# A change to a kernel

A Trainium2 kernel in Tile. Each change is traced through the code before it is run; then its result is given, and at the end why.

## The inputs

From the reference program:

~~~python
D_MODEL = 1024
BATCH = 1
SEQ = 256
DEPTH = 2
N_MIXERS = 2
N_POOL_GROUPS = 4
POOL_GROUP = D_MODEL // N_POOL_GROUPS
POOL_WINDOWS = (2, 4, 8, 16)
N_HEADS = 16
QK_NOPE = 64
QK_ROPE = 32
V_HEAD = 64
Q_LORA = D_MODEL // 4
KV_LORA = D_MODEL // 8
ROPE_THETA = 10000.0
D_FF = 11 * D_MODEL // 4
Q_BLOCK = 128
EPS = 1e-6
N_MOD = 9
N_POOL_LAYERS = (DEPTH + 1) // 2
N_MLA_LAYERS = DEPTH // 2
ATTN_SCALE = (QK_NOPE + QK_ROPE) ** -0.5
kernel_name = "hybrid_pool_mla_macaron_encoder"
_drawn_inputs = setup_inputs
def setup_inputs(seed: int = 0) -> dict:
    key = jax.random.key(seed)
    ks = jax.random.split(key, 20)
    n = jax.random.normal
    f32 = jnp.float32
    return {
        "x": n(ks[0], (BATCH, SEQ, D_MODEL), f32),
        "c": n(ks[1], (BATCH, D_MODEL), f32),
        "ada_w": n(ks[2], (DEPTH, D_MODEL, N_MOD * D_MODEL), f32) * (0.5 * D_MODEL ** -0.5),
        "ada_b": n(ks[3], (DEPTH, N_MOD * D_MODEL), f32) * 0.01,
        "norm_g": 1.0 + 0.05 * n(ks[4], (DEPTH, 6, D_MODEL), f32),
        "ffn_w_in": n(ks[5], (DEPTH, 2, D_MODEL, 2 * D_FF), f32) * D_MODEL ** -0.5,
        "ffn_w_out": n(ks[6], (DEPTH, 2, D_FF, D_MODEL), f32) * D_FF ** -0.5,
        "pool_w": n(ks[7], (N_POOL_LAYERS, N_POOL_GROUPS, POOL_GROUP, POOL_GROUP), f32) * POOL_GROUP ** -0.5,
        "pool_b": n(ks[8], (N_POOL_LAYERS, N_POOL_GROUPS, POOL_GROUP), f32) * 0.01,
        "pool_scale": 1.0 + 0.05 * n(ks[9], (N_POOL_LAYERS, D_MODEL), f32),
        "mla_w_in": n(ks[10], (N_MLA_LAYERS, D_MODEL, Q_LORA + KV_LORA + QK_ROPE), f32) * D_MODEL ** -0.5,
        "mla_q_norm": 1.0 + 0.05 * n(ks[11], (N_MLA_LAYERS, Q_LORA), f32),
        "mla_kv_norm": 1.0 + 0.05 * n(ks[12], (N_MLA_LAYERS, KV_LORA), f32),
        "mla_w_uq": n(ks[13], (N_MLA_LAYERS, Q_LORA, N_HEADS, QK_NOPE + QK_ROPE), f32) * Q_LORA ** -0.5,
        "mla_w_uk": n(ks[14], (N_MLA_LAYERS, KV_LORA, N_HEADS, QK_NOPE), f32) * KV_LORA ** -0.5,
        "mla_w_uv": n(ks[15], (N_MLA_LAYERS, KV_LORA, N_HEADS, V_HEAD), f32) * KV_LORA ** -0.5,
        "mla_w_o": n(ks[16], (N_MLA_LAYERS, N_HEADS * V_HEAD, D_MODEL), f32) * (N_HEADS * V_HEAD) ** -0.5,
    }
def setup_inputs(seed=0):
    import zlib
    import numpy as np
    out = dict(_drawn_inputs(seed))
    spreads = {}
    factors = {'pool_b': 4.215, 'mla_q_norm': 5.6}
    for name, (base, spread) in spreads.items():
        noise = np.random.default_rng([zlib.crc32(name.encode()), seed]).standard_normal(out[name].shape)
        drawn = base * np.exp(spread * noise) if base else spread * noise
        out[name] = __import__('jax').numpy.asarray(drawn.astype(out[name].dtype))
    for name, factor in factors.items():
        out[name] = (out[name] * factor).astype(out[name].dtype)
    return out
~~~

## The kernel

This version passes the check below. Parts that the changes do not touch are left out, as marked.

~~~python
import math
from contextlib import ExitStack
import numpy as np
import concourse.bass as bass
import concourse.tile as tile
from concourse import mybir
from concourse.masks import make_identity
from concourse._compat import with_exitstack
F32 = mybir.dt.float32
F32R = mybir.dt.float32r
AF = mybir.ActivationFunctionType
ALU = mybir.AluOpType
AX = mybir.AxisListType
P = 128
D = 1024
S = 256
NT = S // P
KD = D // P
DFF = 2816
CW = 256
# ... lines 21 to 23 left out
HEADS = 16
NG = 4
GW = D // NG
# ... lines 27 to 32 left out
def kernel_body(
# ... lines 34 to 53 left out
    qtab: bass.AP,
    ktab: bass.AP,
    out: bass.AP,
):
    nc = tc.nc
    PSUM = bass.MemoryType.PSUM
    cpool = ctx.enter_context(tc.tile_pool(name="const", bufs=1))
    hlp = ctx.enter_context(tc.tile_pool(name="hl", bufs=N_HL))
    rawp = ctx.enter_context(tc.tile_pool(name="raw", bufs=N_RAW))
    rowp = ctx.enter_context(tc.tile_pool(name="row", bufs=2))
    smallp = ctx.enter_context(tc.tile_pool(name="small", bufs=2))
    statp = ctx.enter_context(tc.tile_pool(name="stat", bufs=4))
    psum = ctx.enter_context(tc.tile_pool(name="psum", bufs=2, space=PSUM))
# ... lines 67 to 69 left out
        return rawp.tile([P, 2048], F32, tag="raw", name=name)
    def tr_tile(name):
        return psum.tile([P, 512], F32, tag="tr", name=name)
    def acc_tile(t, name):
        return [psum.tile([P, 512], F32, tag=f"acc{t}{hf}", name=f"{name}_{hf}", bufs=1) for hf in range(2)]
    def hT_tile(t, part, name):
        return rowp.tile([P, KD, P], F32R, tag=f"hT{part}{t}", name=name, bufs=1)
# ... lines 77 to 83 left out
    def warm(n, tag, bufs):
        scratch = psum.tile([P, 512], F32, tag=tag, name="warm", bufs=bufs)
        def more(n):
            for _ in range(n):
                nc.tensor.matmul(scratch[:, 0:P], lhsT=ident, rhs=ident, start=True, stop=True)
        more(n)
        return more
    c_col = cpool.tile([P, KD], F32, name="c_col")
    nc.sync.dma_start(c_col, c_in.rearrange("o (p k) -> p (o k)", k=KD))
    xt = [rowp.tile([P, D], F32, tag=f"x{t}", name=f"x{t}", bufs=1) for t in range(NT)]
    def load_x(t):
        nc.sync.dma_start(xt[t], x_in[0, t * P : (t + 1) * P, :])
    ident = cpool.tile([P, P], F32, name="ident")
    make_identity(nc, ident)
    ones = cpool.tile([P, P], F32, name="ones")
    nc.vector.memset(ones, 1.0)
    mhalf = cpool.tile([P, 1], F32, name="mhalf")
    nc.vector.memset(mhalf, -0.5)
    sc = cpool.tile([P, KD], F32, name="sc")
    nc.scalar.activation(sc, c_col, AF.Silu)
    cols = cpool.tile([P, 96 + 144 + 3], F32, name="cols")
# ... lines 105 to 107 left out
    def load_columns(parts, base):
        rows = rowp.tile([P, 512], F32, tag="bc", name="rows", bufs=4)[:, :P]
# ... lines 110 to 130 left out
    class Bulk:
        def __init__(self):
# ... lines 133 to 137 left out
            self.after = []
        def add(self, key, load, high, low):
            self.tasks.append((key, load, high, low))
# ... lines 141 to 161 left out
        def high(self, key):
            i = self.index(key)
            self.advance()
            assert i < self.loaded
            self.high_to(i)
        def high_part(self, key, a, b):
            assert self.tasks[self.highs][0] == key or a > 0
            self.advance()
            assert self.index(key) < self.loaded
            self.tasks[self.index(key)][2](a, b)
            if a == 0:
                self.highs += 1
        def low_part(self, key, a, b, last):
            i = self.index(key)
            self.tasks[i][3](a, b)
            if last:
                assert i == self.done
                self.done += 1
                self.advance()
        def until(self, key):
            i = self.index(key)
            while self.done <= i:
                self.step()
# ... lines 185 to 188 left out
        def finish_pe(self, n=99):
            self.after += [f() for f in self.fin[:n]]
            self.fin = self.fin[n:]
        def finish(self, n=99):
            self.finish_pe(n)
            for f in self.after:
                f()
            self.after = []
    bulk = Bulk()
    def split_work(name, st, put, width=2048):
        def high(lo_=0, hi_=width):
            if lo_ == 0:
                st.append(hl_tile(f"{name}H"))
            nc.scalar.copy(st[1][:, lo_:hi_], st[0][:, lo_:hi_])
# ... lines 203 to 210 left out
        return high, low
    mods = {}
    held = {}
    def ada_vector(layer, m, finish, hold=None, prefetch=None):
        st = {}
        wv = ada_w[layer].rearrange("(p k) n -> p k n", k=KD)
        def load(q):
            def go():
# ... lines 219 to 221 left out
                nc.sync.dma_start(
                    raw.rearrange("p (k n) -> p k n", k=2), wv[:, 2 * q : 2 * q + 2, m * D : (m + 1) * D]
# ... lines 224 to 226 left out
        def compute(q):
            def go(j0=0, j1=2):
                rv = st[q].rearrange("p (k n) -> p k n", k=2)
                if q == 0 and j0 == 0:
                    st["acc"] = rowp.tile([P, D], F32, tag="acc", name=f"aacc{layer}{m}", bufs=3)
# ... lines 232 to 234 left out
                if q == 3 and j1 == 2:
                    if hold is None:
                        bulk.fin += finish.parts(acc) if hasattr(finish, "parts") else [lambda: finish(acc)]
                    else:
                        held[hold] = lambda *banks: finish(acc, *banks)
            return go
        return [(("ada", layer, m, q), load(q), None, compute(q)) for q in range(4)]
    def ada_half(layer, m, hf, accs, pieces=(1, 1)):
        st = {}
        wv = ada_w[layer].rearrange("(p k) n -> p k n", k=KD)
        c0 = m * D + hf * 512
# ... lines 246 to 254 left out
        def compute(q):
            def go():
                rv = st.pop(q).rearrange("p (k n) -> p k n", k=4)
                if m not in accs:
                    accs[m] = rowp.tile([P, D], F32, tag="acc", name=f"aacc{layer}{m}", bufs=3)
# ... lines 260 to 271 left out
    def finish_cols(layer, m, js=range(KD)):
        def go(acc):
# ... lines 274 to 283 left out
            if (layer, m) not in mods:
                mods[layer, m] = cpool.tile([P, KD], F32, name=f"mod{layer}{m}")
            col = mods[layer, m][:, j0 : j0 + n]
            b = C_B + layer * 72 + m * KD + j0
            def after():
# ... lines 289 to 292 left out
            return after
        return go
    def shift_scale(layer, sub, hold=False):
        pieces = []
        for m in (3 * sub, 3 * sub + 1):
            pieces += ada_vector(layer, m, finish_cols(layer, m), (layer, m) if hold else None)
        return pieces
    def reduce_held(layer, m):
        return held.pop((layer, m))()
    def gate(layer, sub, hold=None):
        m = 3 * sub + 2
        rows = []
        def prefetch():
            for hf in range(2):
                for ap in (
                    ada_b[layer : layer + 1, m * D + hf * 512 : m * D + (hf + 1) * 512],
                    norm_g[layer, 2 * sub + 1 : 2 * sub + 2, hf * 512 : (hf + 1) * 512],
                ):
                    r = rowp.tile([P, 512], F32, tag="bc", name="bc", bufs=4)
                    nc.sync.dma_start(r, ap.to_broadcast([P, 512]))
                    rows.append(r)
        def half(acc, dst, hf, ps):
            nc.tensor.matmul(ps, lhsT=ones, rhs=acc[:, hf * 512 : (hf + 1) * 512], start=True, stop=True)
            def after():
# ... lines 317 to 321 left out
            return after
        def row_tile():
            mods[layer, m] = rowp.tile([P, D], F32, tag="G", name=f"G{layer}{sub}", bufs=1)
            return mods[layer, m]
        def finish(acc, banks):
            dst = row_tile()
            afters = [half(acc, dst, hf, banks[hf]) for hf in range(2)]
            def after(halves):
                for hf in halves:
                    afters[hf]()
            return after
# ... lines 333 to 347 left out
    def sumsq_half(ss, src, hf, scale):
        junk = rowp.tile([P, 512], mybir.dt.bfloat16, tag="junk", name="junk", bufs=1)
# ... lines 350 to 357 left out
    def post_norm(t, y, weight, G, early=(0, 1), ss=None):
        tmp = rowp.tile([P, D], F32, tag="xr", name=f"tmp{t}")
# ... lines 360 to 385 left out
    def pre_scale(t, r):
        xr = rowp.tile([P, D], F32, tag="xr", name=f"xr{t}")
        nc.scalar.activation(xr[:, 0:512], xt[t][:, 0:512], AF.Copy, scale=r)
        nc.vector.tensor_scalar(xr[:, 512:1024], xt[t][:, 512:1024], r, None, op0=ALU.mult)
        return xr
    def turn_half(t, hf, xr, ps=None):
        ps = tr_tile(f"ps_h{t}{hf}") if ps is None else ps
        for j in range(4):
            kk = hf * 4 + j
            nc.tensor.transpose(ps[:, j * P : (j + 1) * P], xr[:, kk * P : (kk + 1) * P], ident)
        return ps
    def mod_half(t, hf, ps, hT, layer, sub, on_act):
        A, B = mods[layer, 3 * sub + 1], mods[layer, 3 * sub]
        hh, hl = hT
        pv = ps.rearrange("p (j q) -> p j q", j=4)
        h = rowp.tile([P, 512], F32, tag="hs", name=f"hs{t}{hf}", bufs=4)
# ... lines 402 to 415 left out
        def high():
            if on_act:
                nc.vector.tensor_copy(hh[:, bsl, :], hv)
            else:
                nc.scalar.copy(hh[:, bsl, :], hv)
        def low():
            nc.vector.tensor_sub(hl[:, bsl, :], hv, hh[:, bsl, :].bitcast(F32))
        return high, low, h
    nop = lambda *a: None
    def new_hT(t):
        return hT_tile(t, "H", f"hTH{t}"), hT_tile(t, "L", f"hTL{t}")
    def pre(t, xr, layer, sub, mid=nop):
        hT = new_hT(t)
        h0, l0, _ = mod_half(t, 0, turn_half(t, 0, xr), hT, layer, sub, True)
        h1, l1, _ = mod_half(t, 1, turn_half(t, 1, xr), hT, layer, sub, False)
        mid()
        h0()
        h1()
        l0()
        l1()
        return hT
    class FFN:
# ... lines 438 to 492 left out
        def need_in(self, c, q):
            bulk.until(("wi", self.layer, self.fi, c, q))
        def high_in(self, c, q):
            bulk.high(("wi", self.layer, self.fi, c, q))
        def high_out(self, c):
            bulk.high(("wo", self.layer, self.fi, c))
        def need_out(self, c):
            bulk.until(("wo", self.layer, self.fi, c))
        def mm_in(self, ps, c, t, hT, ks):
            hh, hl = hT
# ... lines 503 to 505 left out
        def act(self, ps, c, t):
            sil = smallp.tile([P, CW], F32, tag="sil", name=f"sil{c}{t}")
            nc.scalar.activation(sil, ps[:, 0:CW], AF.Silu)
            g = smallp.tile([P, CW], F32, tag="g", name=f"g{c}{t}")
            nc.vector.tensor_mul(g, ps[:, CW : 2 * CW], sil)
            self.st[c, t] = g
        def inn(self, c, t, hT, mid=nop):
            ps = psum.tile([P, 512], F32, tag="in", name=f"in{c}{t}")
            self.mm_in(ps, c, t, hT, range(4))
            mid()
            self.mm_in(ps, c, t, hT, range(4, KD))
            return ps
        def tr(self, c, t):
# ... lines 519 to 522 left out
            gh = smallp.tile([P, 2, P], F32R, tag="gH", name=f"gH{c}{t}", bufs=3)
            gl = smallp.tile([P, 2, P], F32R, tag="gL", name=f"gL{c}{t}", bufs=3)
            split(gh, gl, ps[:, 0 : 2 * P].rearrange("p (a q) -> p a q", a=2))
            self.st[c, t] = (gh, gl)
        def outt(self, c, t, mid=nop):
            if t not in self.acc:
                self.acc[t] = acc_tile(t, f"acc{t}")
# ... lines 530 to 540 left out
            for i, (lhs, rhs, a, hf, f, l) in enumerate(parts):
                if i == 6:
                    mid()
# ... lines 544 to 546 left out
        def head(self, hT0, chain1):
            c1 = chain1()
            self.need_in(0, 1)
            ps = self.inn(0, 0, hT0)
# ... lines 551 to 557 left out
            bulk.low_part(wo0, 0, 1024, False)
            next(c1)
            bulk.low_part(wo0, 1024, 2048, True)
            ps = self.inn(1, 0, hT0)
            self.tr(0, 0)
            hT1 = next(c1)
# ... lines 564 to 566 left out
            ps = self.inn(0, 1, hT1, lambda: self.tr(1, 0))
# ... lines 568 to 570 left out
            ps = self.inn(1, 1, hT1)
# ... lines 572 to 575 left out
            return hT1
        def head_first(self, hT, h0, halves):
            pss = {}
            for c in range(3):
                if c > 0:
                    a = acc_tile(c - 1, f"first{c}")
                for t in range(NT):
# ... lines 583 to 588 left out
                    if c == 1:
                        self.mm_in(pss[c, t], c, t, hT[t], range(4))
                    next(halves)
            def rest(c, t):
                if c == 0:
                    hh, hl = hT[t]
# ... lines 595 to 601 left out
                else:
                    self.mm_in(pss[c, t], c, t, hT[t], range(4, KD))
# ... lines 604 to 612 left out
            self.act(pss[1, 0], 1, 0)
            self.need_out(0)
            rest(1, 1)
            self.tr(0, 1)
            self.act(pss[1, 1], 1, 1)
            rest(2, 0)
            self.tr(1, 0)
            self.act(pss[2, 0], 2, 0)
            self.need_out(1)
            self.outt(0, 0)
            self.tr(1, 1)
            rest(2, 1)
            self.act(pss[2, 1], 2, 1)
            self.need_in(3, 0)
            self.outt(1, 0)
            self.tr(2, 0)
            self.need_in(3, 1)
            self.outt(0, 1)
            self.outt(1, 1)
            self.pend_tr, self.pend_out = [(2, 1)], [(2, 0)]
        def unit(self, c, t, hT):
            summed = len(bulk.fin)
            ps = self.inn(c, t, hT)
            if t == 0:
                self.need_in(c + 1, 1)
                bulk.soft(1)
            else:
                self.need_out(c)
                bulk.soft(1)
            self.act(ps, c, t)
            self.tr(*self.pend_tr[0])
            self.pend_out.append(self.pend_tr.pop(0))
            self.pend_tr.append((c, t))
            if len(self.pend_out) > 1:
                self.outt(*self.pend_out.pop(0))
            bulk.finish(min(summed, 1))
        def body(self, c0, hT):
# ... lines 650 to 656 stand in the diff
            self.unit(c10, 0, hT[0])
            while len(self.pend_out) > 1:
                self.outt(*self.pend_out.pop(0))
            ps = self.inn(c9, 1, hT[1])
            self.need_out(c10)
            self.tr(c10, 0)
            self.act(ps, c9, 1)
            bulk.finish()
            self.outt(c9, 0)
            self.outt(c10, 0)
            next_weights()
            self.tr(c9, 1)
            ps = self.inn(c10, 1, hT[1])
# ... lines 670 to 675 stand in the diff
            self.outt(c9, 1, lambda: self.tr(c10, 1))
            if nxt is not None:
                bulk.high_part(nxt, 1024, 2048)
            res = pre0(xr)
            self.outt(c10, 1)
            return res
    pool_st = {}
    def pool_task():
        st = []
        def load():
            raw = raw_tile("pw")
            nc.sync.dma_start(
                raw.rearrange("p (k n) -> p k n", n=GW), pool_w[0].rearrange("g (a p) n -> p (g a) n", p=P)
            )
            st.append(raw)
        def put(h, lo):
            pool_st["w"] = (h.rearrange("p (k n) -> p k n", k=KD), lo.rearrange("p (k n) -> p k n", k=KD))
        bulk.add(("pw",), load, *split_work("pw", st, put))
    def pool_consts():
        mx = hl_tile("mix", F32)
        nc.sync.dma_start(mx.rearrange("p (a n) -> p a n", a=NT), mix.rearrange("(a p) n -> p a n", p=P))
        bs = hl_tile("poolbs", F32)
        nc.sync.dma_start(bs[0:1, 0:D], pool_b[0:1].rearrange("l g n -> l (g n)"))
        nc.sync.dma_start(bs[:, D : 2 * D], pool_scale[0:1, :].to_broadcast([P, D]))
        pool_st.update(mix=mx.rearrange("p (a g n) -> p a g n", a=NT, g=NG), bs=bs, z=hl_tile("poolz", F32))
    def pool_map(t, hT):
        hh, hl = hT
        wh, wl = pool_st["w"]
        z = pool_st["z"][:, t * D : (t + 1) * D]
        copies = []
        for hf in range(2):
            ps = psum.tile([P, 512], F32, tag="in", name=f"z{t}{hf}")
            for g in range(2):
                for a in range(2):
                    k = hf * 4 + g * 2 + a
                    mm3(
# ... lines 712 to 717 left out
    def pool_bias(t):
        acc = acc_tile(t, f"accp{t}")
# ... lines 720 to 728 left out
    def pool_mix(acc, t, tt, groups=range(NG)):
        for g in groups:
            nc.tensor.matmul(
                acc[g // 2][:, (g % 2) * GW : (g % 2 + 1) * GW],
                lhsT=pool_st["mix"][:, tt, g, t * P : (t + 1) * P],
                rhs=pool_st["z"][:, tt * D + g * GW : tt * D + (g + 1) * GW],
                start=False,
                stop=tt == NT - 1 and g % 2 == 1,
            )
    def pool_scale_rows(t, acc, halves=(0, 1)):
        if "y" not in pool_st:
            pool_st["y"] = hl_tile("pooly", F32)
        y = pool_st["y"][:, t * D : (t + 1) * D]
        for hf in halves:
            sl = slice(hf * 512, (hf + 1) * 512)
            nc.vector.tensor_mul(y[:, sl], acc[hf], pool_st["bs"][:, D + hf * 512 : D + (hf + 1) * 512])
        return [y[:, 0:512], y[:, 512:1024]]
    mla = {}
    def mla_tasks():
# ... lines 748 to 756 left out
        for q in range(2):
            add(
                f"mwi{q}",
                lambda raw, q=q: nc.sync.dma_start(
                    raw[:, :n_in].rearrange("p (k n) -> p k n", k=4), wv[:, 4 * q : 4 * q + 4, :]
                ),
                n_in,
                lambda h, lo, q=q: mla.__setitem__(
                    ("win", q),
                    (
                        h[:, :n_in].rearrange("p (k n) -> p k n", k=4),
                        lo[:, :n_in].rearrange("p (k n) -> p k n", k=4),
                    ),
                ),
            )
        def fill_ukv(raw):
            nc.sync.dma_start(raw[:, 0:1024], mla_w_uk)
            nc.sync.dma_start(raw[:, 1024:2048], mla_w_uv)
        add("mukv", fill_ukv, 2048, lambda h, lo: mla.__setitem__("ukv", (h, lo)))
        for q in range(2):
            add(
                f"muq{q}",
                lambda raw, q=q: nc.sync.dma_start(raw, mla_w_uq[q * P : (q + 1) * P, :]),
                2048,
                lambda h, lo, q=q: mla.__setitem__(("uq", q), (h, lo)),
            )
        wov = mla_w_o.rearrange("(j p) d -> p j d", p=P)
        for q in range(4):
            add(
                f"mwo{q}",
                lambda raw, q=q: nc.sync.dma_start(
                    raw.rearrange("p (j d) -> p j d", j=2), wov[:, 2 * q : 2 * q + 2, :]
                ),
                2048,
                lambda h, lo, q=q: mla.__setitem__(
                    ("wo", q), (h.rearrange("p (j d) -> p j d", j=2), lo.rearrange("p (j d) -> p j d", j=2))
# ... lines 793 to 807 stand in the diff
    def mla_latents_sq(t, ps):
        junk = rowp.tile([P, 512], mybir.dt.bfloat16, tag="junk", name="junk", bufs=1)
        ss = statp.tile([P, 2], F32, tag="ss", name="ss")
        nc.scalar.activation(junk[:, :QL], ps[:, :QL], AF.Square, scale=QL**-0.5, accum_out=ss[:, 0:1])
        nc.scalar.activation(junk[:, :KVL], ps[:, QL : QL + KVL], AF.Square, scale=KVL**-0.5, accum_out=ss[:, 1:2])
        cn = rowp.tile([P, 512], F32, tag="hs", name=f"cn{t}", bufs=4)
        kr = statp.tile([P, 64], F32, tag="kr", name="kr", bufs=2)
        nc.vector.tensor_mul(kr, ps[:, QL + KVL : WIN_COLS], mla["ktab"][:, t, :])
        nc.vector.tensor_add(
            cn[:, QL + KVL : 512].rearrange("p (r n) -> p r n", r=4),
            kr[:, 0:32].unsqueeze(1).to_broadcast([P, 4, 32]),
            kr[:, 32:64].unsqueeze(1).to_broadcast([P, 4, 32]),
        )
        return ss, cn
    def mla_latents_norm(t, ps, ss, cn):
        ms = statp.tile([P, 2], F32, tag="ms2", name="ms2")
        nc.vector.tensor_scalar(ms, ss, EPS, None, op0=ALU.add)
        r = statp.tile([P, 2], F32, tag="r2", name="r2")
        nc.gpsimd.tensor_tensor(r, ms, mhalf.to_broadcast([P, 2]), op=ALU.pow)
        def scale():
            nc.vector.tensor_scalar(cn[:, :QL], ps[:, :QL], r[:, 0:1], None, op0=ALU.mult)
            nc.scalar.activation(cn[:, QL : QL + KVL], ps[:, QL : QL + KVL], AF.Copy, scale=r[:, 1:2])
        return scale
    def mla_latT(t, cn):
        if t == 0:
            lats = [rowp.tile([P, D], F32R, tag="acc", name=f"latT{i}", bufs=3) for i in range(2)]
            mla["latT"] = lats
        lq, lk = mla["latT"]
        ts = slice(t * P, (t + 1) * P)
        cqh = lq[:, 0:512].rearrange("p (k q) -> p k q", k=2)
        cql = lq[:, 512:1024].rearrange("p (k q) -> p k q", k=2)
        ckh, ckl = lk[:, 0:256], lk[:, 256:512]
        krh, krl = lk[:, 512:768], lk[:, 768:1024]
        pt = tr_tile(f"ps_lat{t}")
        for j in (2, 3, 0, 1):
            nc.tensor.transpose(pt[:, j * P : (j + 1) * P], cn[:, j * P : (j + 1) * P], ident)
        cs = rowp.tile([P, 512], F32, tag="hs", name=f"cs{t}", bufs=4)
        nc.vector.tensor_mul(
            cs[:, : 3 * P].rearrange("p (j q) -> p j q", j=3),
            pt[:, : 3 * P].rearrange("p (j q) -> p j q", j=3),
            cols[:, C_Q : C_Q + 3].unsqueeze(2).to_broadcast([P, 3, P]),
        )
        split(ckh[:, ts], ckl[:, ts], cs[:, 2 * P : 3 * P])
        split(krh[:, ts], krl[:, ts], pt[:, 3 * P :])
        split(cqh[:, :, ts], cql[:, :, ts], cs[:, : 2 * P].rearrange("p (k q) -> p k q", k=2))
        mla.update(cq=(cqh, cql), ck=(ckh, ckl), kr=(krh, krl))
    def mla_values(t):
        ckh, ckl = mla["ck"]
        uh, ul = mla["ukv"]
        ts = slice(t * P, (t + 1) * P)
        v = rowp.tile([P, D], F32, tag=f"hTH{t}", name=f"v{t}", bufs=1)
        mla["v", t] = v
        copies = []
        pss = acc_tile(1, f"v{t}")
# ... lines 862 to 869 left out
    def preload(func):
        t = statp.tile([P, 1], F32, tag="preload", name="preload")
        nc.scalar.activation(t, mhalf, func)
    def mla_heads(during):
        cqh, cql = mla["cq"]
        ckh, ckl = mla["ck"]
        uh, ul = mla["ukv"]
        kt = [
            rowp.tile([P, KD, P], F32R, tag=f"hTL{s}", name=f"kT{s}", bufs=1)
# ... lines 879 to 882 left out
        def rotary_keys(s):
            for x, kr_x in enumerate(mla["kr"]):
                nc.vector.tensor_copy(kt[s][64:128, 0, x, :], kr_x[64:128, :].bitcast(F32))
                nc.scalar.copy(kt[s][0:64, 1, x, :], kr_x[0:64, :].bitcast(F32))
        oTh = hl_tile("oTH").rearrange("p (j q) -> p j q", j=KD)
        oTl = hl_tile("oTL").rearrange("p (j q) -> p j q", j=KD)
        mla["o"] = (oTh, oTl)
        accs = {}
        st = {}
        LATE = HEADS - 3
        def att(i, h):
            if i not in accs:
                accs[i] = acc_tile(i, f"att{i}")
            return accs[i][h % 2]
        def pe_k(h):
            pr = h // 2
            ps = tr_tile(f"ps_k{pr}")
            wsl = slice(pr * P, (pr + 1) * P)
            mm3(ps[:, :S], uh[:, wsl], ul[:, wsl], ckh, ckl, True, True)
            st["k", pr] = ps
        def k_high(h):
            pr, s = h // 2, (h // 2) % 2
            for o in range(2):
                b = slice(o * 64, o * 64 + 64)
                nc.scalar.copy(kt[s][b, o, 0, :], st["k", pr][b, :S])
        def k_low(h):
            pr, s = h // 2, (h // 2) % 2
            ps = st.pop(("k", pr))
            for o in range(2):
                b = slice(o * 64, o * 64 + 64)
                nc.vector.tensor_sub(kt[s][b, o, 1, :], ps[b, :S], kt[s][b, o, 0, :].bitcast(F32))
        def pe_q(h):
            ps = tr_tile(f"ps_q{h}")
            wsl = slice(h * P, (h + 1) * P)
            for k in range(2):
                wh, wl = mla["uq", k]
                mm3(ps[:, :S], wh[:, wsl], wl[:, wsl], cqh[:, k, :], cql[:, k, :], k == 0, k == 1)
# ... lines 920 to 926 stand in the diff
            nc.scalar.copy(qh, st["q", h])
            st["qh", h] = qh
        def q_low(h):
            ql = smallp.tile([P, S], F32R, tag="gL", name=f"ql{h}", bufs=3)
            nc.vector.tensor_sub(ql, st["q", h], st["qh", h].bitcast(F32))
            st["q", h] = (st.pop(("qh", h)), ql)
        def pe_s(h):
            s = (h // 2) % 2
            qh, ql = st.pop(("q", h))
            ps = psum.tile([P, 512], F32, tag="in", name=f"s{h}")
            for t in range(NT):
                ts = slice(t * P, (t + 1) * P)
                mm3(
                    ps[:, t * S : (t + 1) * S], qh[:, ts], ql[:, ts], kt[s][:, h % 2, 0, :], kt[s][:, h % 2, 1, :],
                    True, True,
                )
            st["s", h] = ps
        def s_max(h):
            nm = statp.tile([P, 2], F32, tag="nm", name=f"nm{h}")
            nc.vector.reduce_max(nm, st["s", h].rearrange("p (t k) -> p t k", t=2), axis=AX.X, negate=True)
# ... lines 947 to 953 stand in the diff
                    p[:, t * S : (t + 1) * S], ps[:, t * S : (t + 1) * S], AF.Exp, bias=nm[:, t : t + 1],
                    accum_out=sm[:, t : t + 1],
                )
            st["p", h] = (p, sm)
        def p_norm(h):
            p, sm = st["p", h]
            rs = statp.tile([P, 2], F32, tag="rs", name=f"rs{h}")
            nc.vector.reciprocal(rs, sm)
            nc.scalar.activation(p[:, 0:S], p[:, 0:S], AF.Copy, scale=rs[:, 0:1])
            nc.vector.tensor_scalar(p[:, S : 2 * S], p[:, S : 2 * S], rs[:, 1:2], None, op0=ALU.mult)
            st["p", h] = p
        def pe_pt(h):
            p = st.pop(("p", h))
            ps = att(0, h) if h < LATE else tr_tile(f"pt{h}")
            pv = ps.rearrange("p (k q) -> p k q", k=2)
            for kk in range(2):
                for t in range(NT):
                    nc.tensor.transpose(
                        pv[:, kk, t * P : (t + 1) * P], p[:, t * S + kk * P : t * S + (kk + 1) * P], ident
                    )
            st["pt", h] = ps
        def pt_copy(h):
            pT = rowp.tile([P, 2, S], F32, tag="xr", name=f"pT{h}")
            nc.scalar.copy(pT, st.pop(("pt", h)).rearrange("p (k q) -> p k q", k=2))
            st["pT", h] = pT
        def pe_pv(h):
            pT = st.pop(("pT", h))
            pr = h // 2
            ps = att(1, h)[:, 0:S] if h < LATE else psum.tile([P, 512], F32, tag="in", name=f"pv{h}")[:, 0:S]
            for kk in range(2):
                nc.tensor.matmul(
                    ps, lhsT=mla["v", kk][:, pr * P : (pr + 1) * P], rhs=pT[:, kk, :], start=kk == 0, stop=kk == 1
                )
            st["o", h] = ps
        def o_high(h):
            b = slice((h % 2) * 64, (h % 2) * 64 + 64)
# ... lines 990 to 993 left out
        def on(i, lag, f):
            if 0 <= i - lag < HEADS:
                f(i - lag)
        even = lambda f: (lambda h: f(h) if h % 2 == 0 else None)
        for i in range(HEADS + 7):
# ... lines 999 to 1017 left out
    def mla_out(t, acc, js):
        oTh, oTl = mla["o"]
        ts = slice(t * P, (t + 1) * P)
        for j in js:
            wh, wl = mla["wo", j // 2]
# ... lines 1023 to 1032 left out
                        start=f,
                        stop=l,
                    )
    f0, f2, f3, f5 = FFN(0, 0), FFN(0, 1), FFN(1, 0), FFN(1, 1)
    accs = {}
    first = ada_half(0, 0, 0, accs) + ada_half(0, 1, 0, accs, (1, 2))
    with_load = lambda t, f: (t[0], lambda: (t[1](), f()), *t[2:])
    first[1] = with_load(first[1], lambda: load_x(0))
    first[2] = with_load(first[2], lambda: load_x(1))
    h01, h11 = ada_half(0, 0, 1, accs), ada_half(0, 1, 1, accs, (1, 2))
    first += [f0.task_in_whole(0, 0), h01[0], f0.task_in(1, 0), h01[1], *h11, f0.task_in_whole(2, 0)]
    ss1 = shift_scale(0, 1)
    first += [f0.task_in(0, 1), ss1[0], f0.task_in(1, 1), ss1[1], f0.task_in(2, 1), f0.task_out(0)]
    first += [ss1[2], f0.task_out(1), ss1[3], f0.task_in(3, 0), f0.task_in(3, 1)]
    for t_ in first:
        bulk.add(*t_)
    ss2 = shift_scale(0, 2, True)
    f0.plan(ss1[4:] + gate(0, 0) + ss2[:4] + gate(0, 1, hold="pool") + ss2[4:6], first_chunk=4, extra_out=2)
    pool_task()
    for t_ in ss2[6:]:
        bulk.add(*t_)
    f2.plan(gate(0, 2) + shift_scale(1, 0) + shift_scale(1, 1))
    f3.plan(gate(1, 0) + shift_scale(1, 2) + gate(1, 1, hold="mla"))
    mla_tasks()
    f5.plan(gate(1, 2))
    def first_rstd(t):
        s2 = statp.tile([P, 2], F32, tag="ss", name="s2")
        for hf in range(2):
            sumsq_half(s2, xt[t][:, hf * 512 : (hf + 1) * 512], hf, 1.0 / 32.0)
        return s2
    def chain1_of(y, weight, G, layer, sub, ss=None):
        def gen():
            r = post_norm(1, y, weight, G, ss=ss)
            yield
            s2 = post_add(1, y, r, G)
            yield
            xr = pre_xr(1, s2)
# ... lines 1070 to 1080 stand in the diff
            lambda acc: post(0, acc, 0.5, G()),
            lambda xr: pre(0, xr, nlayer, nsub),
            lambda s2: pre_xr(0, s2),
# ... lines 1084 to 1089 stand in the diff
    turn_b()
    bulk.finish_pe()
    s20 = first_rstd(0)
    xr0 = pre_xr(0, s20)
    bulk.until(("adah", 1, 0, 0))
    bulk.finish()
    s21 = first_rstd(1)
    xr1 = pre_xr(1, s21)
    hT = [new_hT(0), new_hT(1)]
    turned = [turn_half(0, 0, xr0)]
    warm(6, "acc11", 1)
    turned += [turn_half(1, 0, xr1, psum.tile([P, 512], F32, tag="acc10", name="ps_h10", bufs=1))]
    warm(4, "acc11", 1)
    bulk.until(("adah", 1, 0, 1))
    bulk.finish()
    parts = [mod_half(t, 0, ps, hT[t], 0, 0, t == 1) for t, ps in enumerate(turned)]
    def first_halves():
        bulk.until(("adah", 0, 1, 0))
        yield
        for high, low, _ in parts:
            high()
            low()
        bulk.until(("wi", 0, 0, 1, 0))
        yield
        bulk.until(("adah", 0, 1, 1))
        bulk.finish()
        late = [turn_half(0, 1, xr0)]
        yield
        yield
        bulk.until(("adah", 1, 1, 1))
        f0.high_in(0, 1)
        bulk.finish()
        late += [turn_half(1, 1, xr1)]
        late = [mod_half(t, 1, ps, hT[t], 0, 0, t == 0) for t, ps in enumerate(late)]
        for high, _, _ in late:
            high()
        for _, low, _ in late:
# ... lines 1127 to 1129 left out
    f0.head_first(hT, [p[2] for p in parts], first_halves())
    turn_late = load_columns_late()
    f0.unit(3, 0, hT[0])
    f0.unit(3, 1, hT[1])
    turn_late()
    f0.body(4, hT)
    def to_pool():
        bulk.until(("pw",))
    ada_late = ("ada", 0, 7, 2)
    hT0 = ffn_tail(f0, hT, 0, 0, 0, 1, to_pool, between=lambda: bulk.low_part(ada_late, 0, 1, False))
    pool_consts()
    acc1 = f0.acc[1]
    z0 = pool_map(0, hT0)
    r = post_norm(1, acc1, 0.5, mods[0, 2])
    for dst, src in z0:
        nc.scalar.copy(dst, src)
    s2 = post_add(1, acc1, r, mods[0, 2])
    rows_of_gate = held["pool"]([psum.tile([P, 512], F32, tag="in", name=f"ps_row{hf}") for hf in range(2)])
    rows_of_gate([0])
    accp0 = pool_bias(0)
    pool_mix(accp0, 0, 0)
    xr = pre_xr(1, s2)
    rows_of_gate([1])
    bulk.low_part(ada_late, 1, 2, True)
    hT1 = pre(1, xr, 0, 1)
    accp1 = pool_bias(1)
    (dst0, src0), (dst1, src1) = pool_map(1, hT1)
    bulk.until(("ada", 0, 7, 3))
    f2.high_in(0, 0)
    nc.scalar.copy(dst0, src0)
    nc.scalar.copy(dst1, src1)
    f2.need_in(0, 0)
    f2.high_in(0, 1)
    pool_mix(accp1, 1, 0, (0, 1))
    pool_mix(accp0, 0, 1)
    pool_mix(accp1, 1, 0, (2, 3))
    pool_mix(accp1, 1, 1)
    more = warm(0, "in", 2)
    after = [reduce_held(0, 6)]
    more(2)
    after += [reduce_held(0, 7)]
    more(6)
    y0 = pool_scale_rows(0, accp0)
    r = post_norm(0, y0, 1.0, mods[0, 5], (0,))
    s2 = post_add(0, y0, r, mods[0, 5])
    y1 = pool_scale_rows(1, accp1, (0,))
    xr = pre_xr(0, s2)
    pool_scale_rows(1, accp1, (1,))
    ss = post_sq(y1, 1.0)
    for f in after:
        f()
    wi01 = ("wi", 0, 1, 0, 1)
    bulk.low_part(wi01, 0, 1024, False)
    hT0 = pre(0, xr, 0, 2)
    bulk.low_part(wi01, 1024, 2048, True)
    more(6)
    def next_f3():
        f3.need_in(0, 1)
    hT0 = ffn(f2, hT0, chain1_of(y1, 1.0, mods[0, 5], 0, 2, ss), 0, 2, 1, 0, next_f3, ("wi", 1, 0, 1, 0))
# ... lines 1189 to 1197 stand in the diff
    bulk.low_part(("mukv",), 1024, 2048, False)
# ... lines 1199 to 1251 stand in the diff
    mla_heads(during)
    acc0 = out_acc[0]
    mla_out(0, acc0, range(7, 8))
    f5.need_in(0, 0)
    r = post_norm(0, acc0, 1.0, mods[1, 5])
    s2 = post_add(0, acc0, r, mods[1, 5])
    acc1 = acc_tile(1, "accm1")
    mla_out(1, acc1, range(0, 6))
    f5.high_in(0, 1)
    xr = pre_xr(0, s2)
    hT0 = pre(0, xr, 1, 2)
    f5.need_in(0, 1)
    mla_out(1, acc1, range(6, 8))
    hT1 = f5.head(hT0, chain1_of(acc1, 1.0, mods[1, 5], 1, 2))
    f5.body(2, [hT0, hT1])
    f5.tail([hT0, hT1], lambda acc: post(0, acc, 0.5, mods[1, 8], True), nop, nop, nop)
    post(1, f5.acc[1], 0.5, mods[1, 8], True)
def _shape_constants():
    f = np.float32
    t = np.arange(S)
    mix = np.zeros((S, NG, S), f)
    for g, w in enumerate((2, 4, 8, 16)):
        hi = np.clip(t + w // 2, 0, S)
        lo = np.clip(t - w // 2, 0, S)
        inside = (t[:, None] >= lo[None, :]) & (t[:, None] < hi[None, :])
        mix[:, g, :] = inside / (hi - lo)[None, :].astype(f) - np.eye(S, dtype=f)
    inv = (1.0 / (10000.0 ** (np.arange(0, 32, 2, dtype=f) / f(32)))).astype(f)
    ang = np.arange(S, dtype=f)[:, None] * inv[None, :]
    cos, sin = np.cos(ang).astype(f), np.sin(ang).astype(f)
    ktab = np.concatenate([cos, cos, -sin, sin], axis=1).reshape(NT, P, 64).transpose(1, 0, 2)
    rope = np.concatenate([cos, cos, -sin, sin], axis=1).T
    one = np.ones((64, S), f)
    scale = f(96.0**-0.5)
    qtab = np.stack([np.concatenate([one, rope]), np.concatenate([rope, one])], axis=1) * scale
    return (
        np.ascontiguousarray(mix.reshape(S, NG * S)),
        np.ascontiguousarray(qtab.astype(f)),
        np.ascontiguousarray(ktab),
    )
_INS = [
    "x", "c", "ada_w", "ada_b", "norm_g", "ffn_w_in", "ffn_w_out", "pool_w", "pool_b", "pool_scale",
    "mla_w_in", "mla_q_norm", "mla_kv_norm", "mla_w_uq", "mla_w_uk", "mla_w_uv", "mla_w_o",
    "mix", "qtab", "ktab",
]
def kernel(**inputs):
# ... lines 1297 to 1300 left out
    host["mix"], host["qtab"], host["ktab"] = _shape_constants()
# ... lines 1302 to 1308 left out
    host["mla_w_uq"] = even.reshape(QL, HEADS * P)
    host["mla_w_uk"] = host["mla_w_uk"][0].reshape(KVL, D)
    host["mla_w_uv"] = host["mla_w_uv"][0].reshape(KVL, D)
# ... lines 1312 to 1320 left out
    args.append(nc.dram_tensor("out_0_dram", (1, S, D), F32, kind="ExternalOutput").ap())
# ... lines 1322 to 1325 left out
~~~

## The check

Each version is built for the chip and then run in the instruction-level simulator with its race detector on. The run must end, and the outputs must be finite and agree with the reference within bounds. A version can fail by a data race, a semaphore race, a deadlock, NaN or inf, wrong values, a read of memory that it has not written, or a refusal by the build. The simulator fills memory that was never written with NaN and refuses most reads of bytes that still belong to an earlier tile. Tile gives a tile its slot at its first write; tiles of one tag take their slots in the order in which the code first writes them, while other ready work may be reordered; a deadlock over slots is found when the kernel is built. The race detector takes semaphore waits and drains, with what follows from them, as order. Queue order serves between TensorE's matmuls and transposes, except in the row-tile case below; on another engine it does not order a compute instruction's write after an earlier compute instruction's read, whatever the distance. It also counts as data races, when nothing orders them, two engines on one PSUM bank and 32-partition quadrant, reads included; two matmuls from different row tiles of one tiling mode into one bank and quadrant; and two Pool instructions in which different Q7 cores both read or both write the same 16 partitions, the cores being counted from each operand's start partition. A wait on an engine's compute instruction covers its earlier compute instructions. Most reads of SBUF or PSUM bytes last written under another tensor's name are refused, padding included.

## Change 1, to the kernel above

~~~diff
--- before.py
+++ after.py
@@ -650,7 +650,7 @@
             for c in range(c0, NCH - 2):
                 for t in range(NT):
                     self.unit(c, t, hT[t])
-        def tail(self, hT, post0, pre0, after, next_weights, nxt=None, between=nop):
+        def tail(self, hT, post0, pre0, after, next_weights, nxt=None, between=nop, silu_done=nop):
             c9, c10 = NCH - 2, NCH - 1
             self.unit(c9, 0, hT[0])
             self.need_out(c9)
@@ -670,6 +670,7 @@
             s2 = post0(self.acc[0])
             between()
             self.act(ps, c10, 1)
+            silu_done()
             if nxt is not None:
                 bulk.high_part(nxt, 0, 1024)
             xr = after(s2)
@@ -793,15 +794,18 @@
                 ),
             )
     def mla_consts():
-        tabs = rowp.tile([P, D], F32, tag="acc", name="tabs", bufs=3)
-        mla["qtab"] = tabs[:, 0 : 2 * S].rearrange("p (a n) -> p a n", a=2)
-        mla["ktab"] = tabs[:, 2 * S : 2 * S + NT * 64].rearrange("p (a n) -> p a n", a=NT)
-        nc.sync.dma_start(mla["qtab"], qtab)
+        mla["ktab"] = cpool.tile([P, NT, 64], F32, name="ktabs")
         nc.sync.dma_start(mla["ktab"], ktab)
-    def mla_latents(t, hT):
+    def mla_query_consts():
+        mla["qtab"] = [smallp.tile([P, S], F32, tag="sil", name=f"qtab{a}") for a in range(2)]
+        for a in range(2):
+            nc.sync.dma_start(mla["qtab"][a], qtab[:, a, :])
+    def mla_latents(t, hT, mid=nop):
         hh, hl = hT
         ps = psum.tile([P, 512], F32, tag="in", name=f"lat{t}")
         for k in range(KD):
+            if k == 4:
+                mid()
             wh, wl = mla["win", k // 4]
             mm3(ps[:, :WIN_COLS], hh[:, k, :], hl[:, k, :], wh[:, k % 4, :], wl[:, k % 4, :], k == 0, k == KD - 1)
         return ps
@@ -920,7 +924,7 @@
             st["q", h] = ps
         def q_mod(h):
             qm = smallp.tile([P, S], F32, tag="g", name=f"qm{h}")
-            nc.vector.tensor_mul(qm, st["q", h][:, :S], mla["qtab"][:, h % 2, :])
+            nc.vector.tensor_mul(qm, st["q", h][:, :S], mla["qtab"][h % 2])
             st["q", h] = qm
         def q_high(h):
             qh = smallp.tile([P, S], F32R, tag="gH", name=f"qh{h}", bufs=3)
@@ -947,7 +951,7 @@
             st["nm", h] = nm
         def s_exp(h):
             ps, nm = st.pop(("s", h)), st.pop(("nm", h))
-            p = rowp.tile([P, 512], F32, tag="bc", name=f"p{h}", bufs=4)
+            p = rowp.tile([P, 512], F32, tag="hs", name=f"p{h}", bufs=4)
             sm = statp.tile([P, 2], F32, tag="sm", name=f"sm{h}")
             for t in range(NT):
                 nc.scalar.activation(
@@ -1070,11 +1074,11 @@
             yield
             yield pre(1, xr, layer, sub)
         return gen
-    def ffn(f, hT0, chain1, layer, sub, nlayer, nsub, next_weights, nxt=None):
+    def ffn(f, hT0, chain1, layer, sub, nlayer, nsub, next_weights, nxt=None, silu_done=nop):
         hT1 = f.head(hT0, chain1)
         f.body(2, [hT0, hT1])
-        return ffn_tail(f, [hT0, hT1], layer, sub, nlayer, nsub, next_weights, nxt)
-    def ffn_tail(f, hT, layer, sub, nlayer, nsub, next_weights, nxt=None, between=nop):
+        return ffn_tail(f, [hT0, hT1], layer, sub, nlayer, nsub, next_weights, nxt, silu_done=silu_done)
+    def ffn_tail(f, hT, layer, sub, nlayer, nsub, next_weights, nxt=None, between=nop, silu_done=nop):
         G = lambda: mods[layer, 3 * sub + 2]
         return f.tail(
             hT,
@@ -1084,6 +1088,7 @@
             next_weights,
             nxt,
             between,
+            silu_done,
         )
     bulk.until(("adah", 0, 0, 1))
     turn_g()
@@ -1189,9 +1194,10 @@
     def next_mla():
         bulk.until(("mwi1",))
         mla_consts()
-    hT0 = ffn(f3, hT0, chain1_of(f2.acc[1], 0.5, mods[0, 8], 1, 0), 1, 0, 1, 1, next_mla)
+    hT0 = ffn(f3, hT0, chain1_of(f2.acc[1], 0.5, mods[0, 8], 1, 0), 1, 0, 1, 1, next_mla, silu_done=lambda: preload(AF.Exp))
     acc1 = f3.acc[1]
     lat0 = mla_latents(0, hT0)
+    mla_query_consts()
     r = post_norm(1, acc1, 0.5, mods[1, 2])
     bulk.high(("mukv",))
     s2 = post_add(1, acc1, r, mods[1, 2])
@@ -1199,53 +1205,53 @@
     xr = pre_xr(1, s2)
     ss0, cn0 = mla_latents_sq(0, lat0)
     scale0 = mla_latents_norm(0, lat0, ss0, cn0)
-    hT1 = pre(1, xr, 1, 1, scale0)
-    rows_of_gate = held["mla"](acc_tile(0, "gate_rows"))
-    preload(AF.Exp)
-    mla_latT(0, cn0)
-    bulk.high(("muq0",))
+    hT1 = pre(1, xr, 1, 1)
+    bulk.high_part(("muq0",), 0, 1024)
+    scale0()
+    bulk.low_part(("muq0",), 0, 1024, False)
     bulk.high_part(("muq1",), 0, 1024)
-    bulk.low_part(("mukv",), 0, 1024, True)
-    bulk.low_part(("muq0",), 0, 1024, False)
-    bulk.low_part(("muq1",), 0, 1024, False)
-    lat1 = mla_latents(1, hT1)
+    bulk.high_part(("muq0",), 1024, 2048)
+    def latents_ready():
+        mla_latT(0, cn0)
+        bulk.high_part(("muq1",), 1024, 2048)
+        bulk.low_part(("mukv",), 0, 1024, True)
+    warm(7, "acc00", 1)
+    lat1 = mla_latents(1, hT1, latents_ready)
     copies = mla_values(0)
+    more = warm(9, "in", 2)
     ss1, cn1 = mla_latents_sq(1, lat1)
     scale1 = mla_latents_norm(1, lat1, ss1, cn1)
     for f in copies:
         f()
     scale1()
-    bulk.high_part(("muq1",), 1024, 2048)
+    bulk.low_part(("muq1",), 0, 1024, False)
     mla_latT(1, cn1)
+    more(4)
     out_acc = {}
     def during(i):
-        if i == 0:
+        if i == 1:
             out_acc["v"] = mla_values(1)
-        elif i == 1:
+        elif i == 2:
             for f in out_acc.pop("v"):
                 f()
-        elif i in (2, 3):
-            rows_of_gate([i - 2])
         elif i in (4, 5):
             bulk.low_part((f"muq{i - 4}",), 1024, 2048, True)
-        elif i < 15:
+        elif 6 <= i < 15:
             n, piece = divmod(i - 6, 4)
             if i > 6:
                 m, last = divmod(i - 7, 4)
                 bulk.low_part((f"mwo{m}",), last * 512, last * 512 + 512, last == 3)
             if i < 14:
                 bulk.high_part((f"mwo{n}",), piece * 512, piece * 512 + 512)
-        elif i in (HEADS, HEADS + 1):
-            a = (i - HEADS) * 1024
-            bulk.high_part(("mwo2",), a, a + 1024)
-            if a > 0:
-                bulk.low_part(("mwo2",), 0, 1024, False)
         elif i == HEADS + 2:
+            out_acc["gate"] = held["mla"](acc_tile(1, "gate_rows"))
             out_acc[0] = acc_tile(0, "accm0")
             mla_out(0, out_acc[0], range(0, 4))
-            bulk.low_part(("mwo2",), 1024, 2048, True)
+            bulk.until(("mwo2",))
+            out_acc["gate"]([0])
         elif i == HEADS + 3:
             bulk.until(("mwo3",))
+            out_acc["gate"]([1])
         elif i == HEADS + 5:
             mla_out(0, out_acc[0], range(4, 7))
             preload(AF.Silu)
~~~

### Trace

1. Hunks in order.
   - `tail`: new argument `silu_done`, called after the last `self.act(ps, c10, 1)`.
   - `mla_consts`: `ktab` leaves the "acc" tag for a `cpool` tile [P, 2, 64], 512 B per partition. `qtab` goes to two "sil" tiles [P, 256] through `mla_query_consts`.
   - `mla_latents`: a `mid` call at k == 4.
   - `q_mod`: indexes a list of tiles.
   - `s_exp`: `p` moves from tag "bc" to "hs" (4 slots each).
   - `ffn`, `ffn_tail`: pass `silu_done`, here `preload(AF.Exp)`.
   - MLA prologue: `muq0`/`muq1` splits reordered, `scale0` after `pre`, `mla_latT(0)` inside lat1, warm tiles on "acc00" and "in", gate rows no longer computed here.
   - `during`: values one trip later, gate rows on acc10/acc11 at trips 18 and 19, `mwo2` through `until`.

2. Tables. Host `qtab` is `np.stack([...], axis=1)` of two [128, 256] arrays, so (128, 2, 256), and `qtab[:, a, :]` is [128, 256], equal to the tile. Host `ktab` is transposed to (128, 2, 64), equal to `ktabs`. The readers are `mla["ktab"][:, t, :]` and `mla["qtab"][h % 2]`, the latter multiplied with a [128, 256] PSUM slice on VectorE: one PSUM input, one SBUF input, legal. The `ktab` DMA is issued in `next_mla`, before `mla_latents_sq(0)`; the `qtab` DMAs after lat0, before the heads.

3. Are the "sil" slots free? `smallp` has bufs=2. The earlier users are f3's `sil` tiles; the last is read by `tensor_mul(g, ps..., sil)` in the tail, traced before `mla_query_consts`. Both table tiles then own both slots until `q_mod(15)`. The next `sil` is in `f5.head`, after `mla_heads`. No head step writes that tag, so no cycle.

4. "acc" tag, 3 slots. The held gate accumulator now lives until trip 18, where previously it was released before `latT`. Live set: held accumulator, `latT0`, `latT1`: 3. `tabs`, which used to be the third, is gone. Does a fourth first write fall before trip 18? The next is `aacc18`, made by the low step of ada (1,8,0), which is in the f5 plan after `mwo3`. `bulk.until(("mwo3",))` at trip 19 ends at mwo3, and `latT` is last read by `pe_q` and `pe_k`. Closed.

5. "bc" tag. The gate's prefetched rows keep up to 4 slots until trips 18 and 19. Left in "bc", `p0` would be behind rows released only after the heads; the diff moves `p` to "hs". The next "bc" writer is the prefetch of gate (1,2), whose trigger is among the left-out lines. If its DMA comes early, it waits for the gate `after` steps, which need the held accumulator, `ones` and acc banks, not that DMA. No cycle follows from the printed lines.

6. "hs" tag, 4 slots. First writes in order: hs00, hs01 (hT0), cn0, hs10, hs11, cs0, cn1, cs1, p0, p1 and on. The long one is cn0: first written before `pre(1)`, read by the transposes in `mla_latT(0)`. With cn0 held, hs10 and hs11 take others of the four, hs00/hs01 having been consumed by lat0's inputs. cs0 comes after hs10/hs11, which are read by `low()` in `pre`. cs0, cn1 and cs1 need one slot each; the fourth is left for p0. `p(h)` lives from `s_exp` to `pe_pt`, as it did with four "bc" slots. f5's `mod_half` comes after the loop. Closed.

7. `scale0` after `pre(1)`. It reads lat0 ("in" slot), `r2`, and writes cn0 columns 0:384; columns 384:512 come from `mla_latents_sq`. The four transposes in `mla_latT(0)` read all 512, and it is called after `scale0()`. So every byte is written. Statistics `r` use tag "r2" with 4 slots and only two tiles.

8. Bulk assertions. Tasks: mukv, muq0, muq1, mwo0 to mwo3. `bulk.high(("mukv",))` leaves `highs` at muq0; `high_part(muq0, 0)` matches and moves it to muq1; `high_part(muq1, 0)` moves it to mwo0. The parts with a = 1024 pass by `a > 0`. `loaded` must cover muq1 while mukv is unfinished: the earlier order also took muq1's first part before mukv's last low part, with the same `done`. Lows: mukv last in `latents_ready` (`done` at mukv), muq0 last at trip 4, muq1 last at trip 5, mwo0 at trip 10, mwo1 at trip 14. Each low piece follows the high piece of its columns: muq0 0:1024, 1024:2048 at trip 4; muq1 0:1024 after `scale1`, 1024:2048 at trip 5. `pe_q(0)` needs muq0 and muq1 lows of columns 0:128, present.

9. hl slots. Before lat1 the order becomes muq0H, muq0L, muq1H; muq1L moves after lat1. The earlier order wanted muq1L before lat1, so demand while the four `mwi` tiles are live falls by one. N_HL is left out.

10. `mid` inside lat1. The four transposes write a "tr" bank, while lat1 accumulates in an "in" bank. By the Trainium skill's PSUM page, `first_mm` clears bits only in the bank it writes, so lat1's partial sum survives. `mla_values(0)` then finds `mla["ck"]`, set in `latents_ready`, and the whole of `ukv` low, completed there.

11. Warm tiles. acc00: f3's acc[0] was consumed by `post0`; the scratch precedes `att0` and no one reads it. "in": lat0, lat1, scratch, then s0. The scratch takes lat0's slot once `scale0` and the squares have read it; s0 takes lat1's slot after `scale1`; s1 waits for `more(4)`, which depends on nothing later. The operands `ident` are written. Closed.

12. `during` trips. Trip 0 and trip 3 now match no branch: `6 <= i < 15` excludes them. Trip 1 makes v1 in acc10/acc11, trip 2 copies it out. `pe_pv(0)` must be traced after trip 2's copies; the lags are left out, but the path of head 0 passes q, s, max, exp, norm, transpose and copy, and the range runs to lag 7. Trip 6 takes mwo0 0:512, trip 13 mwo1's last, trip 14 the last low. Trip 18 `until(("mwo2",))` starts with `done` and `highs` at mwo2. `mla_out(0, ..., range(0, 4))` uses only wo 0 and 1.

13. Gate rows at trip 18 in acc10/acc11. Question: is `att1` finished? Heads at or above LATE = 13 use an "in" tile, so only heads up to 12 remain. If `o_high(12)` is traced at trip 19, the gate matmul waits for `att1`'s release, and head 12 reads nothing of the gate, so this closes if ready work can pass it. `accm1` comes after the loop, behind both `after` halves. `mods[1, 5]` is set at trip 18 and first read by `post_norm(0, acc0, ...)` after the heads. Its "G" slot was freed by `post_norm(1, acc1, 0.5, mods[1, 2])`. Closed as no cycle.

14. `preload(AF.Exp)` writes its own statp tile from `mhalf`; between it and the heads only Copy, Identity and Square run. SBUF grows by 512 B; the total cannot be formed from the printed lines.

15. Weighing: no fault found. The riskiest new access is the gate matmul into acc10/acc11 at trip 18 with its accumulator and rows held that long; it closes on `if h < LATE` and on `p` leaving "bc". What remains is the hidden lags and the space total. The forecast is a pass.

Verdict before the run: it passes the check (chance of passing: 85 in 100).

### Result

The version passed the check.

## Why change 1 passed

A near version deadlocked:

~~~text
DeadlockException: Deadlock detected!
Tile mwo2_5386 (needed by I-5387, InstDMACopy from kernel.py::787) is waiting for a slot of tag 'raw' of pool 'raw' (bufs=4); all of that tag's slots are held by muq0_4860, muq1_4901, mwo0_4907, mwo1_5151.
Tile p0_5299 (needed by I-5301, InstActivation from kernel.py::954) is waiting for a slot of tag 'bc' of pool 'row' (bufs=4); all of that tag's slots are held by bc_4592, bc_4594, bc_4596, bc_4598.
If the tiles on a line above must be live at the same time, raise bufs= for their tag or give some of them another tag.
  line 1326, in kernel: with _tile.TileContext(nc) as tc, tc.manual_schedule():
~~~

From that version to this one (the hunks that bear on the fault; 9 others are left out):

~~~diff
--- before.py
+++ after.py
@@ -949,5 +952,5 @@
         def s_exp(h):
             ps, nm = st.pop(("s", h)), st.pop(("nm", h))
-            p = rowp.tile([P, 512], F32, tag="bc", name=f"p{h}", bufs=4)
+            p = rowp.tile([P, 512], F32, tag="hs", name=f"p{h}", bufs=4)
             sm = statp.tile([P, 2], F32, tag="sm", name=f"sm{h}")
             for t in range(NT):
~~~

The riskiest change is holding the gate accumulator and its four prefetched rows until trip 18. `out_acc["gate"]([0])` and `out_acc["gate"]([1])` read the rows at trips 18 and 19. Until then the rows fill all four "bc" slots.

What keeps this right is the `s_exp` line `p = rowp.tile([P, 512], F32, tag="hs", ...)`. The near version kept `tag="bc"`; its gate lines are not printed, but its message shows four "bc" tiles still held at p0, which fits late gate rows. Its message says p0_5299 waits for a "bc" slot while bc_4592, bc_4594, bc_4596 and bc_4598 hold all four. Those are likely the rows of `gate(1, 1)`.

With `tag="bc"` put back, the cycle closes in the code of this version. The rows are released only by the gate's `after`, which needs the matmuls into `acc_tile(1, "gate_rows")`. That tile has one slot per bank and follows `att1`, written by `pe_pv`. `pe_pv` needs the probabilities, so p0 must come first. The rule is Tile's: slots of one tag go in order of first write and are freed after the tile's last access, here a read.

The message's other line, mwo2_5386 waiting on "raw", names muq0, muq1, mwo0 and mwo1 as holders. Their remaining splits stand in `during` trips 4 to 14, so that wait is likely a consequence of p0.

With "hs", the tiles before p0 (hs10, hs11, cn0, cs0, cn1, cs1) have last readers traced before the heads.

On a chip. No chip run of this version is shown, and a pass in the simulator leaves that open.

The trace in hindsight. The forecast was right. Step 5 decided it: it saw that p0 left in "bc" would stand behind the rows. Step 6 closed the new tag.

Step 5 is false in "released only after the heads". The rows' readers are traced at trips 18 and 19, inside `for i in range(HEADS + 7)`, which runs trips 0 to 22. The single slots of acc10 and acc11, which step 13 names, already close the cycle, and so does the written order that `tc.manual_schedule()` keeps on each engine.

The result settles the doubts over the "bc" prefetch of `gate(1, 2)`, the trip 18 bank reuse and the space total. Steps 9, 12 and 13 rested on left-out lines: N_HL, the lags and the place of `o_high`. Step 13 also leaned on "ready work can pass it".

To carry over. When a change delays the last reader of prefetched tiles, list every tile of the same tag first written before that reader, and check whether the reader itself depends on one of them.
